# A change to a kernel

A Trainium2 kernel in Tile. Each change is traced through the code before it is run; then its result is given, and at the end why.

## The inputs

From the reference program:

~~~python
D_MODEL = 1024
BATCH = 1
SEQ = 512
DEPTH = 1
ATTN_HEADS = 8
ATTN_KV_HEADS = 2
ATTN_GROUP = ATTN_HEADS // ATTN_KV_HEADS
HEAD_DIM = 64
WINDOW = 128
BLOCK = 128
NUM_BUCKETS = 32
MAX_DISTANCE = 128
GLA_HEADS = 4
GLA_KEY_DIM = D_MODEL // 2
GLA_VAL_DIM = D_MODEL
GLA_HEAD_K = GLA_KEY_DIM // GLA_HEADS
GLA_HEAD_V = GLA_VAL_DIM // GLA_HEADS
GLA_GATE_RANK = 16
GLA_GATE_TAU = 16.0
GLA_CHUNK = 64
D_FF = -(-8 * D_MODEL // (3 * 256)) * 256
PLE_DIM = 256
EPS = 1e-6
SPLITS = (ATTN_HEADS * HEAD_DIM, ATTN_KV_HEADS * HEAD_DIM, ATTN_KV_HEADS * HEAD_DIM,
          GLA_KEY_DIM, GLA_KEY_DIM, GLA_VAL_DIM, GLA_GATE_RANK, GLA_VAL_DIM,
          D_MODEL, D_MODEL)
D_IN = (ATTN_HEADS * HEAD_DIM + 2 * ATTN_KV_HEADS * HEAD_DIM + 2 * GLA_KEY_DIM
        + 2 * GLA_VAL_DIM + GLA_GATE_RANK + 2 * D_MODEL)
kernel_name = "hybrid_swa_gla_gated_merge"
_first_inputs = setup_inputs
_narrow_inputs = setup_inputs
~~~

The reference program's inputs, by name, type and shape:

~~~text
x: float32 [1, 512, 1024]
p: float32 [1, 1, 512, 256]
w_in: float32 [1, 1024, 5904]
w_gk2: float32 [1, 16, 512]
b_gk: float32 [1, 512]
sinks: float32 [1, 8]
rel_table: float32 [32, 8]
w_proj_attn: float32 [1, 512, 1024]
w_proj_gla: float32 [1, 1024, 1024]
gla_norm: float32 [1, 256]
w_out: float32 [1, 1024, 1024]
norm_mix: float32 [1, 1024]
norm_ffn: float32 [1, 1024]
w_ffn_in: float32 [1, 1024, 5632]
w_ffn_out: float32 [1, 2816, 1024]
norm_ple: float32 [1, 1024]
w_ple_gate: float32 [1, 1024, 1024]
w_ple: float32 [1, 256, 1024]
norm_final: float32 [1024]
~~~

## The kernel

This version passes the check below. Parts that the changes do not touch are left out, as marked.

~~~python
from contextlib import ExitStack, nullcontext
from itertools import chain
import concourse.bass as bass
import concourse.tile as tile
from concourse import mybir
from concourse.masks import make_identity
from concourse._compat import with_exitstack
F32 = mybir.dt.float32
F32R = mybir.dt.float32r
U8 = mybir.dt.uint8
AF = mybir.ActivationFunctionType
ALU = mybir.AluOpType
AX = mybir.AxisListType
P = 128
S = 512
D = 1024
NT = S // P
KD = D // P
EPS = 1e-6
SMALL = (16, 8, 4, 2, 1)
NB = 384
NEG = -1e30
C_QA, C_KA, C_VA = 0, 512, 640
C_QG, C_KG, C_VG = 768, 1280, 1792
C_GK, C_OG, C_GA, C_GG = 2816, 2832, 3856, 4880
D_FF = 2816
# ... lines 27 to 53 left out
):
# ... lines 55 to 62 left out
    cpool = ctx.enter_context(tc.tile_pool(name="cpool", bufs=1))
    big = ctx.enter_context(tc.tile_pool(name="big", bufs=16))
    wp = ctx.enter_context(tc.tile_pool(name="wp", bufs=4))
    tp = ctx.enter_context(tc.tile_pool(name="tp", bufs=8))
    sm = ctx.enter_context(tc.tile_pool(name="sm", bufs=4))
    psum = ctx.enter_context(tc.tile_pool(name="psum", bufs=8, space=bass.MemoryType.PSUM))
    dram = ctx.enter_context(tc.tile_pool(name="dram", bufs=1, space=bass.MemoryType.DRAM))
    ALL = slice(None)
    def tok(t):
        return slice(t * P, (t + 1) * P)
    def a8(name, shape=(P, 4, S), dt=F32):
        return big.tile(list(shape), dt, tag="a8", name=name)
    def t2(name, shape=(P, 512), dt=F32):
        return tp.tile(list(shape), dt, tag="t2", name=name)
    def bank(name):
        return psum.tile([P, 512], F32, tag="ps", name=name)
    class Split:
        def __init__(self, name, n=KD):
            self.hi = [a8(f"{name}_h{i}", dt=F32R) for i in range(-(-n // 4))]
            self.lo = [a8(f"{name}_l{i}", dt=F32R) for i in range(-(-n // 4))]
        def part(self, i, *at):
            return self.hi[i][(ALL,) + at], self.lo[i][(ALL,) + at]
        def rows(self, k):
            return self.part(k // 4, k % 4, ALL)
        def tile(self, k, t):
            return self.part(k // 4, k % 4, tok(t))
    def split(dst, src, scale=None, eng=nc.vector):
        hi, lo = dst
        if scale is None:
            ins = nc.scalar.copy(hi, src)
            eng.tensor_tensor(out=lo, in0=src, in1=hi.bitcast(F32), op=ALU.subtract)
        else:
            ins = nc.scalar.activation(hi, src, AF.Copy, scale=scale)
            nc.vector.scalar_tensor_tensor(
                out=lo, in0=src, scalar=scale, in1=hi.bitcast(F32), op0=ALU.mult, op1=ALU.subtract
            )
        return ins.ins
    def mm3(ps, l, r, first, last, more=False):
        kw = dict(skip_group_check=True) if more else {}
        nc.tensor.matmul(ps, lhsT=l[0], rhs=r[0], start=first, stop=False, **kw)
        nc.tensor.matmul(ps, lhsT=l[0], rhs=r[1], start=False, stop=False, **kw)
        nc.tensor.matmul(ps, lhsT=l[1], rhs=r[0], start=False, stop=last, **kw)
# ... lines 105 to 113 left out
    def u_quad(name, mat, c0):
        units.append((name, None, [[((ALL,), mat[:, 4 * kh : 4 * kh + 4, c0 : c0 + 256])] for kh in range(2)]))
    def u_rows(name, mat, k0, n, c0, ncol=512, per=2):
        for u in range(n // per):
            k = k0 + per * u
            units.append((f"{name}{u}", (per, ncol), [((ALL,), mat[:, k : k + per, c0 : c0 + ncol])]))
    for u in range(4):
        ks = slice(2 * u, 2 * u + 2)
        units.append(
            (
                f"v0{u}",
# ... lines 125 to 131 left out
    u_rows("v2", wk, 0, KD, C_VG + 512, 256, 4)
    units.append(("ka", (KD, 128), [((ALL,), wk[:, :, C_KA : C_KA + 128])]))
    u_rows("v1", wk, 0, KD, C_VG)
    for i in range(2):
        for kh in range(2):
            pieces = []
            for g in range(2):
                c0 = C_QA + (4 * g + 2 * i) * 64
                pieces.append(((ALL, ALL, slice(128 * g, 128 * g + 128)), wk[:, 4 * kh : 4 * kh + 4, c0 : c0 + 128]))
            units.append((f"qa{i}{kh}", (4, 256), pieces))
    for i in range(4):
        u_quad(f"qk{i}", wk, C_QG + 256 * i)
    for i in range(4):
        u_quad(f"og{i}", wk, C_OG + 256 * i)
    for i in range(4):
        u_rows(f"ga{i}", wk, 0, KD, C_GA + 256 * i, 256, 4)
        units.append(
            (
                f"pa{i}",
# ... lines 151 to 157 left out
        u_rows(f"pg{i}", wpg, 0, KD, 256 * i, 256, 4)
    for i in range(2):
        u_rows(f"wo{i}", wo, 0, KD, 512 * i)
    for i in range(2):
        u_rows(f"pl{i}", wpl, 0, 2, 512 * i)
    FFN = ((0, 8), (8, 8), (16, 6))
    for gi, (f0, nf) in enumerate(FFN):
        for i in range(nf // 2):
            u_quad(f"fg{gi}{i}", wfi, (f0 + 2 * i) * P)
            u_quad(f"fu{gi}{i}", wfi, D_FF + (f0 + 2 * i) * P)
        for i in range(2):
            u_rows(f"fo{gi}{i}", wfo, f0, nf, 512 * i)
    GATE = ((0, 512, 2), (512, 256, 4), (768, 256, 4))
    for i, (c0, ncol, per) in enumerate(GATE):
        u_rows(f"gt{i}", wpgt, 0, KD, c0, ncol, per)
    class Weights:
        RAW, WS, SUMS, AHEAD = 4, 2, 5, 2
        POOL = ("qk",)
        def __init__(self):
            self.raw, self.whole, self.sums, self.ready = [], [], {}, []
            self.pos = 0
            self.after = None
            self.loads, self.parts = [], []
            for name, shape, pieces in units:
                if shape is None:
                    self.loads += [None] * (len(self.loads) % 2)
                first = len(self.loads)
                if shape is None:
                    self.loads += [(f"{name}r{kh}", (4, 256), src) for kh, src in enumerate(pieces)]
                    self.parts += [(f"{name}.{j}", ("cols", j), first) for j in range(4)]
                else:
                    self.loads.append((f"{name}r", shape, pieces))
                    self.parts.append((name, ("all", 0), first))
        def load_to(self, i):
            while len(self.raw) <= min(i, len(self.loads) - 1):
                n = len(self.raw)
                if n % 2 == 0:
                    self.whole.append(wp.tile([P, 2, 1024], F32, tag="raw", name=f"raw{n // 2}", bufs=self.RAW // 2))
                if self.loads[n] is None:
                    self.raw.append(None)
                    continue
                name, (kt, ncol), pieces = self.loads[n]
                t = self.whole[-1][:, n % 2, 0 : kt * ncol].rearrange("p (k c) -> p k c", k=kt)
                for dst, src in pieces:
                    self.dma = nc.sync.dma_start(t[dst], src)
                self.raw.append(t)
        def sums_to(self, i):
            for name, (kind, j), r in self.parts[: i + 1]:
                if kind == "all" or j or r in self.sums:
                    continue
                def sub(out, a, b, op=ALU.subtract, eng=nc.gpsimd):
                    with tc.issue_after(self.after) if self.after else nullcontext():
                        eng.tensor_tensor(out=out, in0=a, in1=b, op=op)
                self.load_to(r + 1)
                s31, s24 = self.sums[r] = [wp.tile([P, 2, 4, P], F32, tag="ws", name=f"{name}s{i}", bufs=self.WS) for i in range(2)]
                w = self.whole[r // 2]
                at = lambda o, step: bass.AP(tensor=w.tensor, offset=w.offset + o, ap=[list(w.ap[0]), [step, 2], [256, 4], [1, P]])
                sub(s31, at(0, 1024 + P), at(P, 0), eng=nc.vector)
                sub(s24[:, 0], s31[:, 1], self.raw[r][:, :, 0:P], ALU.add)
                sub(s24[:, 1], self.raw[r + 1][:, :, 0:P], s24[:, 0])
        def split_to(self, i):
            while len(self.ready) <= min(i, len(self.parts) - 1):
                n = len(self.ready)
                name, (kind, j), r = self.parts[n]
                self.load_to(r + 1 if kind == "cols" else r)
                shape = {"all": self.loads[r][1], "cols": (1 if j == 3 else 2, 4, P)}[kind]
                w = tuple(wp.tile([P, *shape], F32R, tag=f"w{x}", name=f"{name}_{x}") for x in "hl")
                at = lambda *k: (w[0][(ALL,) + k], w[1][(ALL,) + k])
                if kind == "all" and name[:2] == "gt":
                    kt, ncol = shape
                    raw = self.raw[r]
                    for k in range(kt):
                        split(at(k), raw[:, k, :], scale=gple[:, int(name[3:]) * kt + k, :])
                elif name[:2] == "qa":
                    src = self.raw[r].rearrange("p k (g e d) -> p k e g d", g=2, e=2)
                    for i in range(2):
                        split(tuple(x[:, :, tok(i)].rearrange("p k (g d) -> p k g d", g=2) for x in w), src[:, :, i])
                elif kind == "all":
                    split(w, self.raw[r], eng=nc.gpsimd if name == "v01" else nc.vector)
                elif j == 0 and name[:2] not in self.POOL:
                    split(w, self.whole[r // 2].rearrange("p h (k c) -> p h k c", k=4)[:, :, :, 0:P])
                elif j == 0:
                    for kh in range(2):
                        split(at(kh), self.raw[r + kh][:, :, 0:P], eng=nc.gpsimd if kh else nc.vector)
                elif j == 3:
                    split(at(0), self.raw[r + 1][:, :, P:], eng=nc.gpsimd if name[:2] in self.POOL else nc.vector)
                else:
                    self.sums_to(n)
                    split(w, self.sums[r][2 - j])
                self.ready.append(w)
                self.load_to(r + self.RAW)
        def take(self, name, ahead=AHEAD):
            assert self.parts[self.pos][0] == name, (self.parts[self.pos][0], name)
            self.split_to(self.pos + ahead)
            if ahead:
                self.sums_to(self.pos + self.SUMS)
            self.pos += 1
            return self.ready[self.pos - 1]
    W = Weights()
    def aside(dst, src):
        with tc.issue_after(W.dma.ins):
            nc.sync.dma_start(dst, src)
    ident = cpool.tile([P, P], F32, name="ident")
    make_identity(nc, ident)
    mhalf = cpool.tile([P, 1], F32, name="mhalf")
    nc.gpsimd.memset(mhalf, -0.5)
    junk = cpool.tile([P, 512], mybir.dt.bfloat16, name="junk")
    def gain_tile(dst, g):
        nc.gpsimd.dma_start(dst, g.rearrange("(o d) -> o d", o=1).broadcast_to([P, D]))
        return [(dst, ALL)]
    def rsqrt(a, name):
        r = sm.tile([P, 1], F32, tag="rstd", name=name)
        return r, nc.gpsimd.tensor_tensor(out=r, in0=a, in1=mhalf, op=ALU.pow)
    def mean_eps(ss, n, name, eps=EPS):
        r = sm.tile([P, 1], F32, tag="ms", name=name)
        nc.vector.tensor_scalar(out=r, in0=ss, scalar1=1.0 / n, scalar2=eps, op0=ALU.mult, op1=ALU.add)
        return r
    def add_mean(ss, n, rest, name):
        r = sm.tile([P, 1], F32, tag="ms2", name=name)
        nc.vector.scalar_tensor_tensor(out=r, in0=ss, scalar=1.0 / n, in1=rest, op0=ALU.mult, op1=ALU.add)
        return r
    def norm_a(src, gain, xn, name):
        s2 = sm.tile([P, 2], F32, tag="s2", name=name)
        for i in range(2):
            nc.scalar.activation(junk, src[:, i * 512 : (i + 1) * 512], AF.Square, accum_out=s2[:, i : i + 1])
        m = add_mean(s2[:, 1:2], D, mean_eps(s2[:, 0:1], D, name + "m"), name + "n")
        r, ins = rsqrt(m, name + "r")
        for g, cs in gain:
            nc.vector.scalar_tensor_tensor(out=xn[:, cs], in0=src[:, cs], scalar=r, in1=g, op0=ALU.mult, op1=ALU.mult)
        return ins
    x0 = [a8(f"x0_{i}", (P, 2, D)) for i in range(2)]
    xn = a8("xn0", (P, 2, D))
    raw = [a8(f"hr{kh}") for kh in range(2)]
    g8 = t2("g8", (KD, P))
    first = nc.sync.dma_start(x0[0][:, 0, 0:512], x[tok(0), 0:512])
    nc.scalar.dma_start(x0[0][:, 0, 512:1024], x[tok(0), 512:1024])
    nc.scalar.dma_start(g8, norm_mix.rearrange("(k d) -> k d", d=P))
    for t in range(1, NT):
        with tc.issue_after(first.ins):
            W.load_to(min(2 * t - 1, 3))
        with tc.issue_after(W.dma.ins):
            first = nc.sync.dma_start(x0[t // 2][:, t % 2, :], x[tok(t), :])
    ones = t2("ones", (P, 512), mybir.dt.bfloat16)
    nc.vector.memset(ones, 1.0)
    idle = bank("idle")
    def warm(n):
        for _ in range(n):
            ins = nc.tensor.matmul(idle, lhsT=ones[:, 0:P], rhs=ones, start=True, stop=True)
        return ins.ins
    gmix = cpool.tile([P, KD, 1], F32, name="gmix")
    ps = bank("gT")
    with tc.issue_after(warm(5)):
        ins = nc.tensor.transpose(out=ps[:, 0:KD], in_=g8, identity=ident[0:KD, 0:KD])
    nc.vector.tensor_copy(gmix[:, :, 0], ps[:, 0:KD])
    with tc.issue_after(ins.ins):
        warm(6)
    class HQuads(Split):
        def sums(self):
            (r11, r12), (r21, r22) = ((r[:, :, 0:256], r[:, :, 256:512]) for r in raw)
            self.t = {}
            for x, o, a, b in (("t1", r11, r11, r12), ("t3", r12, r22, r12), ("t2", r22, r22, r11), ("t4", r21, r21, r22)):
                self.t[x] = a8(f"h_{x}", (P, 2, 4, 256), F32R)
                minus = x == "t3"
                nc.vector.tensor_tensor(out=o, in0=a, in1=b, op=ALU.add if minus else ALU.subtract)
                split((self.t[x][:, 0], self.t[x][:, 1]), o, scale=-1.0 if minus else None)
                yield
        def q(self, x):
            if x[0] == "t":
                return self.t[x][:, 0], self.t[x][:, 1]
            return self.part(int(x[1]) - 1, ALL, slice(256 * (int(x[2]) - 1), 256 * int(x[2])))
    hT = HQuads("h")
    kv = a8("kv", (P, 2, 512))
    k_aT = kv[:, 0, :]
    v_a = kv[:, 1, :].rearrange("p (t d) -> p t d", t=NT)
    v_g = [a8(f"v_g{i}", (P, NT, 512)) for i in range(2)]
    gple = cpool.tile([P, KD, 1], F32, name="gple")
    gk_low = cpool.tile([P, NT, 16], F32, name="gk_low")
    def n0a(t):
        src, dst, name = x0[t // 2][:, t % 2, :], xn[:, t % 2, :], f"n0_{t}"
        s2 = sm.tile([P, 2], F32, tag="s2", name=name)
        nc.scalar.activation(junk, src[:, 0:512], AF.Square, accum_out=s2[:, 0:1])
        if t:
            sq = nc.scalar.activation(junk, src[:, 512:1024], AF.Square, accum_out=s2[:, 1:2])
        else:
            sq = nc.vector.scalar_tensor_tensor(
                out=dst[:, 512:1024], in0=src[:, 512:1024], scalar=1.0, in1=src[:, 512:1024],
                op0=ALU.mult, op1=ALU.mult, accum_out=s2[:, 1:2],
            )
        m = add_mean(s2[:, 1:2], D, mean_eps(s2[:, 0:1], D, name + "m"), name + "n")
        r, _ = rsqrt(m, name + "r")
        nc.vector.tensor_scalar_mul(dst[:, 0:512], src[:, 0:512], r)
        return nc.scalar.activation(dst[:, 512:1024], src[:, 512:1024], AF.Copy, scale=r).ins
    def n0b(t):
        for half in range(2):
            ps = bank(f"n0_{t}t{half}")
            for j in range(4):
                nc.tensor.transpose(out=ps[:, tok(j)], in_=xn[:, t % 2, tok(half * 4 + j)], identity=ident)
            dst = raw[half][:, :, tok(t)]
            nc.vector.tensor_tensor(
                out=dst, in0=ps.rearrange("p (j t) -> p j t", j=4),
                in1=gmix[:, 4 * half : 4 * half + 4, :].broadcast_to([P, 4, P]), op=ALU.mult,
            )
            ins = split(hT.part(half, ALL, tok(t)), dst)
        return ins
    def tok_mms(ps, w, lhs, t, k0, nk, ncol, first, last):
        for k in range(nk):
            mm3(
                ps[:, :ncol],
                lhs.tile(k0 + k, t),
                (w[0][:, k, :], w[1][:, k, :]),
                first and k == 0,
                last and k == nk - 1,
            )
    def v0_evac(t, ps):
        nc.scalar.copy(v_a[:, t, :], ps[:, 0:128])
        nc.vector.tensor_copy(v_g[1][:, t, 256:512], ps[:, 128:384])
        return nc.vector.tensor_copy(gk_low[:, t, :], ps[:, 384:400]).ins
    with tc.issue_after(n0a(0)):
        W.split_to(0)
    with tc.issue_after(n0b(0)):
        n0a(1)
        W.split_to(1)
    us = []
    for t in range(NT):
        ps = bank(f"v0ps{t}")
        for u in range(4):
            if t == 0:
                us.append(W.take(f"v0{u}", 0))
            tok_mms(ps, us[u], hT, t, 2 * u, 2, 400, u == 0, u == 3)
            if u == 0 and t + 2 < NT:
                last = n0a(t + 2)
            if u == 3 and t + 1 < NT:
                n0b(t + 1)
            if t == NT - 1 and u >= 1:
                with tc.high_priority(offset=1000):
                    W.split_to(W.pos + u - 1)
        done = v0_evac(t, ps)
    bgk = cpool.tile([P, 4], F32, name="bgk")
    glag = cpool.tile([P, 2], F32, name="glag")
    sink = cpool.tile([P, 8], F32, name="sink")
    nsink = cpool.tile([P, 8], F32, name="nsink")
    rt = cpool.tile([32, 8], F32, name="rt")
# ... lines 400 to 413 left out
    nbgk = cpool.tile([P, 4], F32, name="nbgk")
    masks = cpool.tile([P, 6, 32], U8, name="masks")
    with tc.issue_after(done):
        nc.vector.tensor_copy(rts, rt.unsqueeze(1).broadcast_to([32, 16, 8]))
        nc.vector.tensor_scalar_mul(glag, glag, 0.5)
        nc.vector.tensor_scalar_mul(nsink, sink, -1.0)
        nc.vector.tensor_scalar_mul(nbgk, bgk, -1.0)
        nc.vector.tensor_copy(masks, mraw)
    def tok_inner(name, lhs, k0, nk, ncol, evac, per=2):
        nu = nk // per
        pss = [bank(f"{name}ps{t}") for t in range(NT)]
        for u in range(nu):
            w = W.take(f"{name}{u}")
            for t in range(NT):
                tok_mms(pss[t], w, lhs, t, k0 + per * u, per, ncol, u == 0, u == nu - 1)
                if u == nu - 1:
                    evac(t, pss[t])
                if t % 2:
                    yield
    def tok_outer(name, lhs, k0, nk, ncol, evac, per=2, order=(0, 1, 2, 3)):
        nu = nk // per
        ws = [W.take(f"{name}{u}", 0) for u in range(nu)]
        for t in order:
            ps = bank(f"{name}ps{t}")
            for u in range(nu):
                tok_mms(ps, ws[u], lhs, t, k0 + per * u, per, ncol, u == 0, u == nu - 1)
                if u == nu - 1:
                    evac(t, ps)
                if t == order[-1]:
                    W.split_to(W.pos + u)
                if u % 2:
                    yield
    def fm_mms(ps, w, cols, rhs, k0, nk, first, last):
        for k in range(nk):
            mm3(ps, (w[0][:, k, cols], w[1][:, k, cols]), rhs.rows(k0 + k), first and k == 0, last and k == nk - 1)
    def quad_pair(name, act, c, evac):
        pa, pb, pc = (bank(f"{name}p{x}") for x in "abc")
        H = (slice(0, 256), slice(256, 512))
        def product(ps, w, i, x, first=True):
            hi, lo = act.q(x)
            for k in range(4):
                mm3(ps, (w[0][:, i, k, :], w[1][:, i, k, :]), (hi[:, k, :], lo[:, k, :]), first and k == 0, k == 3, not first)
        def add(out, a, b):
            with tc.high_priority(offset=1000):
                nc.vector.tensor_tensor(out=out, in0=a, in1=b, op=ALU.add)
        def copy(out, a):
            with tc.high_priority(offset=1000):
                nc.scalar.copy(out, a)
        part = t2(f"{name}u"), t2(f"{name}v")
        p1, u2, u3, u4 = (part[i // 2][:, H[i % 2]] for i in range(4))
        run = pa[:, H[0]]
        w = W.take(f"{name}.0")
        product(run, w, 0, "b11")
        copy(p1, run)
        product(pb[:, H[0]], w, 1, "b21")
        add(c[0][:, H[0]], pb[:, H[0]], p1)
        yield
        w = W.take(f"{name}.1")
        product(run, w, 0, "t2", False)
        copy(u2, run)
        product(pc[:, H[0]], w, 1, "b22")
        add(u4, pc[:, H[0]], u2)
        yield
        w = W.take(f"{name}.2")
        product(run, w, 0, "t3", False)
        copy(u3, run)
        product(pb[:, H[1]], w, 1, "t1")
        add(c[0][:, H[1]], pb[:, H[1]], u4)
        evac(0)
        add(c[1][:, H[1]], pb[:, H[1]], u3)
        yield
        w = W.take(f"{name}.3")
        product(run, w, 0, "t4", False)
        copy(c[1][:, H[0]], run)
        evac(1)
        yield
    def fm_pair(name, act, evac):
        pss = [bank(f"{name}p{x}") for x in "ab"]
        for kh in range(2):
            w = W.take(f"{name}{kh}")
            for e in range(2):
                fm_mms(pss[e], w, tok(e), act, 4 * kh, 4, kh == 0, kh == 1)
                if kh:
                    evac(e, pss[e])
                yield
    def drive(stream, other=None, rate=1):
        for _ in stream:
            if other is not None:
                for _ in range(rate):
                    next(other, None)
    drive(tok_inner("v2", hT, 0, KD, 256, lambda t, ps: nc.scalar.copy(v_g[1][:, t, 0:256], ps[:, 0:256]), 4))
    ps = bank("bias_ps")
    nc.tensor.matmul(ps[:, 0:NB], lhsT=rts.rearrange("b r h -> b (r h)"), rhs=oh[0:32, 0:NB], start=True, stop=True)
    bv = t2("bv")
    nc.vector.tensor_tensor(out=bv[:, 0:NB], in0=ps[:, 0:NB], in1=band[:, 0:NB], op=ALU.add)
    bvd = dram.tile([16, 8, NB], F32, name="bvd")
    nc.gpsimd.dma_start(bvd.rearrange("r h u -> (r h) u"), bv[:, 0:NB])
    bias = a8("bias", (P, 8, 256))
    for a in range(P // 16):
        bsrc = bass.AP(tensor=bvd.tensor, offset=bvd.offset + 127 - 16 * a, ap=[[8 * NB - 1, 16], [NB, 8], [1, 256]])
        nc.gpsimd.dma_start(bias[16 * a : 16 * a + 16], bsrc)
    qa = a8("qa")
    qs = []
    k4 = a8("k4", (P, 4, 512), F32R)
    ks, kl = [k4[:, g, :] for g in range(2)], [k4[:, 2 + g, :] for g in range(2)]
    half = (slice(0, 64), slice(64, 128))
    for g in range(2):
        nc.gpsimd.memset(kl[g][half[1 - g]].bitcast(F32), 0.0)
    def stack_k():
        for g in range(2):
            split((ks[g][half[g]], kl[g][half[g]]), k_aT[half[g]], eng=nc.gpsimd)
            nc.sync.dma_start(ks[g][half[1 - g]].bitcast(F32), ks[g][half[g]].bitcast(F32))
    def stack_q(i):
        if not qs:
            qs.extend(a8(f"qs{g}", dt=F32R) for g in range(2))
        t = slice(2 * i, 2 * i + 2)
        for g in range(2):
            q = qa[half[g], t, P:]
            split((qs[g][half[g], t, P:], q.bitcast(F32R)), q, eng=nc.gpsimd if g else nc.vector)
            nc.sync.dma_start(qs[g][half[1 - g], t, P:].bitcast(F32), q)
    def attn_proj():
        w = W.take("ka")
        ps = bank("kaps")
        for kh in range(2):
            fm_mms(ps, (w[0][:, 4 * kh : 4 * kh + 4], w[1][:, 4 * kh : 4 * kh + 4]), ALL, hT, 4 * kh, 4, kh == 0, kh == 1)
            if kh:
                nc.scalar.copy(k_aT, ps)
                stack_k()
            yield
        yield from tok_inner("v1", hT, 0, KD, 512, lambda t, ps: nc.scalar.copy(v_g[0][:, t, :], ps))
    def attn_q():
        for i in range(2):
            yield from fm_pair(f"qa{i}", hT, lambda e, ps: nc.scalar.copy(qa[:, 2 * i + e, :], ps))
            stack_q(i)
    G, E = a8("G"), a8("E")
# ... lines 549 to 578 left out
    vd = dram.tile([2, P, NT * 512], F32, name="vd")
    decay = log_decay()
    ap = attn_proj()
    for _ in range(4):
        next(ap)
    aside(vd[1], v_g[1].rearrange("p t d -> p (t d)"))
    drive(ap, decay, 2)
    for _ in decay:
        pass
    aside(vd[0], v_g[0].rearrange("p t d -> p (t d)"))
    Gd = dram.tile([P, 4 * S], F32, name="Gd")
    aside(Gd, G.rearrange("p h t -> p (h t)"))
    drive(attn_q(), hT.sums())
    oaT = Split("oa", 0)
    oaT.hi, oaT.lo = qs[:1], qs[1:]
    s_all = a8("s_all", (P, 2, 4, 256))
    def attention():
# ... lines 596 to 598 left out
        def spans(n):
            nk = 1 if n == 0 else 2
            return nk, nk * P, (n + 1 - nk)
        def scores(j):
# ... lines 603 to 606 left out
            for pair in range(2):
# ... lines 608 to 618 left out
                nc.vector.scalar_tensor_tensor(
                    out=s[:, 2 * pair : 2 * pair + 2, :], in0=ps[:, :, :w], scalar=0.125, in1=bias[:, hs, 256 - w : 256],
                    op0=ALU.mult, op1=ALU.add,
                )
            mx = sm.tile([P, 4], F32, tag="mx", name=f"mx{j}")
            nc.vector.tensor_reduce(out=mx, in_=s, axis=AX.X, op=ALU.max, negate=True)
            sk = sink[:, 4 * g : 4 * g + 4]
            nm = sm.tile([P, 4], F32, tag="nm", name=f"nm{j}")
            nc.vector.tensor_tensor(out=nm, in0=mx, in1=nsink[:, 4 * g : 4 * g + 4], op=ALU.min)
            dl = sm.tile([P, 4], F32, tag="dl", name=f"dl{j}")
            nc.vector.tensor_tensor(out=dl, in0=sk, in1=nm, op=ALU.add)
            es = sm.tile([P, 4], F32, tag="es", name=f"es{j}")
            nc.scalar.activation(es, dl, AF.Exp)
            su = sm.tile([P, 4], F32, tag="su", name=f"su{j}")
            for a in range(4):
                nc.scalar.activation(s[:, a, :], s[:, a, :], AF.Exp, bias=nm[:, a : a + 1], accum_out=su[:, a : a + 1])
            de = sm.tile([P, 4], F32, tag="de", name=f"de{j}")
            nc.vector.tensor_add(de, su, es)
            rd = sm.tile([P, 4], F32, tag="rd", name=f"rd{j}")
# ... lines 638 to 640 left out
        def transposes(j):
            n, g = items[j]
            nk, w, kb = spans(n)
            s = s_all[:, j % 2, :, :w]
            pTs[j] = []
            for b in range(nk):
                pst = bank(f"pt{j}{b}")
                for a in range(4):
                    nc.tensor.transpose(out=pst[:, tok(a)], in_=s[:, a, tok(b)], identity=ident)
                pT = t2(f"pT{j}{b}")
                nc.scalar.copy(pT, pst)
                pTs[j].append(pT)
        def values(j):
            n, g = items[j]
# ... lines 655 to 663 left out
            if g:
                split(oaT.part(0, ALL, tok(n)), pov[n].rearrange("p (t q) -> p t q", t=4))
        for j in range(len(items) + 1):
            if j < len(items):
                scores(j)
                yield
# ... lines 670 to 678 left out
    sild = dram.tile([8, P, 512], F32, name="sild")
    def gla_qk():
        for i in range(4):
            yield from quad_pair(f"qk{i}", hT, [kq[i % 2][:, e, 1 - i // 2, :] for e in range(2)], lambda e: None)
    def gla_gate(pairs):
        gw = a8(f"gw{pairs[0]}")
        for i in pairs:
            c = [gw[:, 2 * (i % 2) + e, :] for e in range(2)]
            def evac(e):
                aside(sild[2 * i + e], c[e])
            yield from quad_pair(f"og{i}", hT, c, evac)
    att = attention()
    drive(gla_qk(), att)
    drive(gla_gate((0, 1)), att)
    TAU = -1.0 / 16.0
    ogd = dram.tile([8, P, 512], F32, name="ogd")
    Gs = {}
    def load_decay(h):
        Gs[h] = t2(f"G{h}")
        aside(Gs[h], Gd[:, 512 * h : 512 * h + 512])
# ... lines 699 to 701 left out
    def gla_head(h):
        both, G_ = kq[h // 2][:, h % 2], Gs.pop(h)
        k_, q_ = both[:, 0], both[:, 1]
        own = a8(f"own{h}", (P, 2, 1024))
# ... lines 706 to 709 left out
        dsc = sm.tile([P, NT, 32], F32, tag="dsc", bufs=2, name=f"dsc{h}")
        nc.gpsimd.memset(dsc, 0.0)
        nc.gpsimd.memset(sc, 0.0)
        Z = {}
        def prep(b):
# ... lines 715 to 726 left out
        def small(i, l, r):
            ps = bank(f"lv{h}_{i}")[:, 0 : NT * 32].rearrange("p (c t) -> p c t", c=NT)
            for c in range(NT):
                for b in range(0, P, 32):
                    at = slice(c * P + b, c * P + b + 32)
                    nc.tensor.matmul(ps[b : b + 32, c, :], lhsT=l[:, at], rhs=r[:, at], start=True, stop=True)
            nc.vector.copy_predicated(
                out=dsc, mask=masks[:, i, :].unsqueeze(1).broadcast_to([P, NT, 32]), data=ps
            )
# ... lines 736 to 762 left out
        dcy = sm.tile([P, NT], F32, tag="dcy", name=f"dcy{h}")
# ... lines 764 to 787 left out
        def update(c):
            pu = bank(f"u{h}{c}")
            nc.tensor.matmul(pu[:, 0:256], lhsT=kdt[:, tok(c)], rhs=v_[:, c, :], start=True, stop=True)
            new = sm.tile([P, 256], F32, tag="state", bufs=2, name=f"st{h}{c}")
            if c == 0:
                nc.scalar.copy(new, pu[:, 0:256])
            else:
                nc.vector.scalar_tensor_tensor(
                    out=new, in0=state[-1], scalar=dcy[:, c : c + 1], in1=pu[:, 0:256], op0=ALU.mult, op1=ALU.add
                )
            state.append(new)
        def output(c):
            po = bank(f"o{h}{c}")
            nc.tensor.matmul(po[:, 0:256], lhsT=sc[:, c, :], rhs=v_[:, c, :], start=True, stop=(c == 0))
            if c:
                nc.tensor.matmul(po[:, 0:256], lhsT=qd[:, tok(c)], rhs=state[c], start=False, stop=True)
            ss = sm.tile([P, 1], F32, tag="ss", name=f"os{h}{c}")
            nc.scalar.activation(junk[:, 0:256], po[:, 0:256], AF.Square, accum_out=ss)
            r, _ = rsqrt(mean_eps(ss, 256, f"om{h}{c}", EPS * P), f"or{h}{c}")
            nc.scalar.activation(v_[:, c, :], po[:, 0:256], AF.Copy, scale=r)
# ... lines 808 to 830 left out
        for j in range(2):
# ... lines 832 to 836 left out
            nc.vector.scalar_tensor_tensor(
                out=o, in0=ps, scalar=glag[:, j : j + 1], in1=sl[:, j, :], op0=ALU.mult, op1=ALU.mult
            )
            aside(ogd[k], o)
        yield
    def gla():
        live, h, age = [], 0, 0
        while live or h < 4:
            if h < 4 and (not live or age >= 7):
                live.append(gla_head(h))
                h, age = h + 1, 0
            for g in list(live):
                if next(g, "end") == "end":
                    live.remove(g)
            age += 1
            yield
    def times_gate(out, t, y, eng=nc.vector):
        eng.scalar_tensor_tensor(out=out, in0=t, scalar=1.0, in1=y, op0=ALU.add, op1=ALU.mult)
    mgd = dram.tile([4, 2, 2, P, 512], F32, name="mgd")
    def gates_a():
        for i in range(4):
            sgs = [gw[:, 2 * (i % 2) + e, :] for e in range(2)]
            yield from fm_pair(f"ga{i}", hT, lambda e, ps: nc.scalar.activation(sgs[e], ps, AF.Tanh, scale=0.5))
            w = W.take(f"pa{i}")
            for e in range(2):
                f = 2 * i + e
                ps = bank(f"yaps{f}")
                fm_mms(ps, w, tok(e), oaT, 0, 4, True, True)
                times_gate(sgs[e], sgs[e], ps)
                aside(mgd[i, 0, e], sgs[e])
                yield
    lin = chain(att, gla())
    drive(gla_gate((2, 3)), lin)
    gw = a8("gw")
    drive(gates_a(), lin)
    mx = Split("mx")
    def gates_g():
        for i in range(4):
            c = [t2(f"sgg{i}{e}") for e in range(2)]
            def evac(e, ps):
                nc.scalar.activation(c[e], ps, AF.Tanh, scale=0.5)
                aside(mgd[i, 1, e], c[e])
            yield from fm_pair(f"gg{i}", hT, evac)
    def og_splits():
        for i in range(2):
            o = a8(f"ogr{i}")
            aside(o, ogd[4 * i : 4 * i + 4].rearrange("k p t -> p k t"))
            for h in range(2):
                ks_ = slice(2 * h, 2 * h + 2)
                split(ogT.part(i, ks_, ALL), o[:, ks_, :])
                yield
    gg = gates_g()
    for _ in range(4):
        next(gg)
        next(lin, None)
    for _ in lin:
        pass
    ogT = Split("og")
    ogs = og_splits()
    drive(gg, ogs)
    for _ in ogs:
        pass
    for i in range(4):
# ... lines 900 to 902 left out
        c = [t2(f"yg{i}{e}") for e in range(2)]
        def evac(e, ps):
            times_gate(c[e], mg[:, 1, e], ps)
            nc.vector.tensor_tensor(out=c[e], in0=c[e], in1=mg[:, 0, e], op=ALU.add)
            split(mx.rows(2 * i + e), c[e])
        drive(fm_pair(f"pg{i}", ogT, evac))
    class Quads:
        def __init__(self, name):
            self.name = name
            self.qs = {x: a8(f"{name}_{x}", (P, 2, 4, 256), F32R) for x in ("b11", "b21", "b22", "t1", "t2", "t3", "t4")}
            self.banks = {}
        def q(self, x):
            return self.qs[x][:, 0], self.qs[x][:, 1]
        def transposes(self, xn, t):
            b = []
            for kh in range(2):
                ps = bank(f"{self.name}t{t}{kh}")
                for j in range(4):
                    nc.tensor.transpose(out=ps[:, tok(j)], in_=xn[:, tok(4 * kh + j)], identity=ident)
                b.append(ps)
            self.banks[t] = b
        def column(self, t):
            def put(x, src, scale=None):
                q = self.qs[x]
                split((q[:, 0, :, tok(t)], q[:, 1, :, tok(t)]), src.rearrange("p (k s) -> p k s", k=4), scale)
            def diff(x, a, b, minus=False):
                d = t2(f"{self.name}{x}{t}")
                nc.vector.tensor_tensor(out=d, in0=a, in1=b, op=ALU.add if minus else ALU.subtract)
                put(x, d, -1.0 if minus else None)
                return d
            (b11, b21), (b12, b22) = self.banks.pop(t), self.banks.pop(t + 2)
            put("b11", b11)
            put("b21", b21)
# ... lines 936 to 943 left out
    def xrow(t):
        return xr[t // 2][:, t % 2, :]
    for t in range(NT):
        nc.gpsimd.dma_start(xrow(t), x[tok(t), :])
    gffn = a8("gffn", (P, D))
    gffn = gain_tile(gffn, norm_ffn)
    pin = a8("pin", (P, NT, 256))
    nc.gpsimd.dma_start(pin, p.rearrange("(t p) d -> p t d", p=P))
    def add_x(i, then=None):
        def evac(t, ps):
            dst = xrow(t)[:, i * 512 : (i + 1) * 512]
            with tc.high_priority(offset=2000):
                nc.vector.scalar_tensor_tensor(out=dst, in0=ps, scalar=0.5, in1=dst, op0=ALU.mult, op1=ALU.add)
            if then is not None:
                then(t)
        return evac
    class Normed:
        def __init__(self, gain, name, order):
            self.gain, self.name, self.order = gain, name, order
            self.xn = a8(f"{name}xn", (P, 2, D))
            self.hT = Quads(name)
        def at(self, t):
            return self.xn[:, self.order.index(t) % 2, :]
        def then(self, t):
            with tc.high_priority(offset=2000):
                ins = norm_a(xrow(t), self.gain, self.at(t), f"{self.name}{t}").ins
            W.after = W.after or ins
            i = self.order.index(t)
            if i:
                self.done(self.order[i - 1])
            if i == 3:
                self.hT.column(0)
        def done(self, t):
            self.hT.transposes(self.at(t), t)
            if t == 3:
                self.hT.column(1)
    pT_ = a8("pT", (P, 2, 2, S), F32R)
    def p_transposed():
        for k in range(2):
            ps = bank(f"pt{k}")
            for t in range(NT):
                nc.tensor.transpose(out=ps[:, tok(t)], in_=pin[:, t, tok(k)], identity=ident)
            split((pT_[:, 0, k, :], pT_[:, 1, k, :]), ps)
            yield
    class PT:
        def tile(self, k, t):
            return pT_[:, 0, k, tok(t)], pT_[:, 1, k, tok(t)]
    drive(tok_inner("wo0", mx, 0, KD, 512, add_x(0)), p_transposed())
    h2 = Normed(gffn, "h2", (0, 2, 1, 3))
    drive(tok_outer("wo1", mx, 0, KD, 512, add_x(1, h2.then), order=h2.order))
    pwd = dram.tile([NT, P, D], F32, name="pwd")
    def p_proj():
        for i in range(2):
            def evac(t, ps):
                o = t2(f"pl{i}{t}o")
                nc.scalar.mul(o, ps, 0.5)
                aside(pwd[t, :, 512 * i : 512 * i + 512], o)
            yield from tok_inner(f"pl{i}", PT(), 0, 2, 512, evac)
    pp = p_proj()
    next(pp)
    next(pp)
    h2.done(NT - 1)
    drive(pp)
    xT = Split("xT")
    r3, part = {}, {}
    def x_half(i):
        for t in (0, 1, 2, 3):
            ps = bank(f"xt{i}{t}")
            for j in range(4):
                nc.tensor.transpose(out=ps[:, tok(j)], in_=xrow(t)[:, tok(4 * i + j)], identity=ident)
            split(xT.part(i, ALL, tok(t)), ps.rearrange("p (j t) -> p j t", j=4))
            ss = sm.tile([P, 1], F32, tag="s2", name=f"x{i}{t}s")
            nc.scalar.activation(junk, xrow(t)[:, 512 * i : 512 * i + 512], AF.Square, accum_out=ss)
            if i == 0:
                part[t] = cpool.tile([P, 1], F32, name=f"x3{t}")
                nc.vector.tensor_scalar(out=part[t], in0=ss, scalar1=4.0 / D, scalar2=4.0 * EPS, op0=ALU.mult, op1=ALU.add)
            else:
                m = add_mean(ss, D / 4, part[t], f"x{i}{t}m")
                r3[t] = cpool.tile([P, 1], F32, name=f"r3{t}")
                nc.gpsimd.tensor_tensor(out=r3[t], in0=m, in1=mhalf, op=ALU.pow)
            yield
    for gi, (f0, nf) in enumerate(FFN):
        act = Split(f"act{gi}", nf)
        def inner():
            for i in range(nf // 2):
                gs, us = ([t2(f"{x}{gi}{i}{e}") for e in range(2)] for x in "gu")
                def silu(e):
                    nc.scalar.activation(gs[e], gs[e], AF.Silu)
                def mult(e):
                    nc.vector.tensor_tensor(out=us[e], in0=us[e], in1=gs[e], op=ALU.mult)
                    split(act.rows(2 * i + e), us[e])
                yield from quad_pair(f"fg{gi}{i}", h2.hT, gs, silu)
                yield from quad_pair(f"fu{gi}{i}", h2.hT, us, mult)
        def add_x2(i):
            def evac(t, ps):
                dst = xrow(t)[:, 512 * i : 512 * i + 512]
                nc.vector.tensor_tensor(out=dst, in0=ps, in1=dst, op=ALU.add)
            return evac
        drive(inner())
        drive(tok_inner(f"fo{gi}0", act, 0, nf, 512, add_x2(0)))
        last_half = tok_inner(f"fo{gi}1", act, 0, nf, 512, add_x2(1))
        if gi < len(FFN) - 1:
            drive(last_half)
        else:
            drive(last_half, x_half(0), 1)
    yt = a8("yt", (P, 2, D))
    pw = [a8(f"pw{i}", (P, NT, 512)) for i in range(2)]
    for i in range(2):
        aside(pw[i], pwd.rearrange("t p d -> p t d")[:, :, 512 * i : 512 * i + 512])
    gfin = gain_tile(a8("gfin", (P, D)), norm_final)
    part2, rs = {}, {}
    def finish(t):
        y = yt[:, t % 2, :]
        nc.scalar.activation(y[:, 0:384], xrow(t)[:, 0:384], AF.Copy, scale=rs[t])
        nc.vector.tensor_scalar_mul(y[:, 384:1024], xrow(t)[:, 384:1024], rs[t])
        nc.sync.dma_start(out[tok(t), :], y)
    def ple_evac(i):
        c0, ncol, _ = GATE[i]
        def evac(t, ps):
            cs = slice(c0, c0 + ncol)
            xs = xrow(t)[:, cs]
            sg = t2(f"sgp{i}{t}")[:, :ncol]
            sig = nc.scalar.activation(sg, ps[:, :ncol], AF.Tanh, scale=r3[t])
            times_gate(sg, sg, pw[c0 // 512][:, t, c0 % 512 : c0 % 512 + ncol])
            nc.vector.tensor_tensor(out=xs, in0=xs, in1=sg, op=ALU.add)
            ss = sm.tile([P, 1], F32, tag="ss", name=f"nf{t}{i}s")
            nc.scalar.activation(junk[:, :ncol], xs, AF.Square, accum_out=ss)
            if i == 0:
                part2[t] = cpool.tile([P, 1], F32, name=f"nf{t}")
                nc.vector.tensor_scalar(out=part2[t], in0=ss, scalar1=1.0 / D, scalar2=EPS, op0=ALU.mult, op1=ALU.add)
            elif i == 1:
                nc.vector.scalar_tensor_tensor(
                    out=part2[t], in0=ss, scalar=1.0 / D, in1=part2[t], op0=ALU.mult, op1=ALU.add
                )
            else:
                m = add_mean(ss, D, part2[t], f"nf{t}m")
                r, _ = rsqrt(m, f"nf{t}r")
            nc.vector.tensor_tensor(out=xs, in0=xs, in1=gfin[0][0][:, cs], op=ALU.mult)
            if i == 2:
                if t:
                    with tc.issue_after(sig.ins):
                        finish(t - 1)
                rs[t] = r
                if t == NT - 1:
                    finish(t)
        return evac
    later = x_half(1)
    for i, (c0, ncol, per) in enumerate(GATE):
        if i == 0:
            drive(tok_inner(f"gt{i}", xT, 0, KD, ncol, ple_evac(i), per), later, 1)
        else:
            drive(tok_outer(f"gt{i}", xT, 0, KD, ncol, ple_evac(i), per))
_INS = [
    "x", "p", "w_in", "w_gk2", "b_gk", "sinks", "rel_table", "w_proj_attn", "w_proj_gla", "gla_norm",
    "w_out", "norm_mix", "norm_ffn", "w_ffn_in", "w_ffn_out", "norm_ple", "w_ple_gate", "w_ple", "norm_final",
]
def _shape_constants():
# ... lines 1101 to 1107 left out
    bucket = np.where(d < 16, d, np.minimum(large, 31))
    onehot = ((np.arange(32)[:, None] == bucket[None, :]) & valid[None, :]).astype(np.float32)
    band = np.repeat(np.where(valid, 0.0, NEG).astype(np.float32)[None, :], 8, axis=0)
    s = np.arange(P)[:, None]
    t = s // 32 * 32 + np.arange(32)[None, :]
    ms = [(s // (2 * b) == t // (2 * b)) & (s // b % 2 == 0) & (t // b % 2 == 1) for b in SMALL] + [s == t]
    masks = np.stack(ms, axis=1).astype(np.float32)
    return {"c_onehot": onehot, "c_band": band, "c_masks": np.ascontiguousarray(masks)}
def kernel(**inputs):
    import numpy as np
    import concourse.bacc as bacc
    from concourse.bass_utils import run_bass_kernel_spmd
    nc = bacc.Bacc("TRN2", target_bir_lowering=False, num_devices=1)
    arrays, args = {}, []
# ... lines 1122 to 1125 left out
    for name, a in arrays.items():
        args.append(nc.dram_tensor(name, a.shape, mybir.dt.from_np(a.dtype), kind="ExternalInput").ap())
    args.append(nc.dram_tensor("out", (1, S, D), F32, kind="ExternalOutput").ap())
    with tile.TileContext(nc) as tc:
        hybrid_layer(tc, *args)
    r = run_bass_kernel_spmd(nc, [arrays], core_ids=[0])
    return r.results[0]["out"]
~~~

## The check

Each version is built for the chip and then run in the instruction-level simulator with its race detector on. The run must end, and the outputs must be finite and agree with the reference within bounds. A version can fail by a data race, a semaphore race, a deadlock, NaN or inf, wrong values, a read of memory that it has not written, or a refusal by the build. The simulator fills memory that was never written with NaN and refuses most reads of bytes that still belong to an earlier tile. Tile gives a tile its slot at its first write; tiles of one tag take their slots in the order in which the code first writes them, while other ready work may be reordered; a deadlock over slots is found when the kernel is built.

## Change 1, to the kernel above

~~~diff
--- before.py
+++ after.py
@@ -188,10 +188,14 @@
                 else:
                     self.loads.append((f"{name}r", shape, pieces))
                     self.parts.append((name, ("all", 0), first))
+        def far(self, i):
+            return i < len(self.loads) and self.loads[i] is not None and self.loads[i][0][0] == "f"
         def load_to(self, i):
             while len(self.raw) <= min(i, len(self.loads) - 1):
                 n = len(self.raw)
-                if n % 2 == 0:
+                if n % 2 == 0 and self.far(n) and n // 2 % 3 == 0:
+                    self.whole.append(a8(f"raw{n // 2}", (P, 2, 1024)))
+                elif n % 2 == 0:
                     self.whole.append(wp.tile([P, 2, 1024], F32, tag="raw", name=f"raw{n // 2}", bufs=self.RAW // 2))
                 if self.loads[n] is None:
                     self.raw.append(None)
@@ -245,7 +249,7 @@
                     self.sums_to(n)
                     split(w, self.sums[r][2 - j])
                 self.ready.append(w)
-                self.load_to(r + self.RAW)
+                self.load_to(r + self.RAW + 2 * self.far(r + self.RAW + 2))
         def take(self, name, ahead=AHEAD):
             assert self.parts[self.pos][0] == name, (self.parts[self.pos][0], name)
             self.split_to(self.pos + ahead)
@@ -446,7 +450,15 @@
     def fm_mms(ps, w, cols, rhs, k0, nk, first, last):
         for k in range(nk):
             mm3(ps, (w[0][:, k, cols], w[1][:, k, cols]), rhs.rows(k0 + k), first and k == 0, last and k == nk - 1)
-    def quad_pair(name, act, c, evac):
+    def flush(late):
+        while late:
+            late.pop(0)()
+    def quad_pair(name, act, c, evac, late=None):
+        def done(e):
+            if late is None:
+                evac(e)
+            else:
+                late.append(lambda: evac(e))
         pa, pb, pc = (bank(f"{name}p{x}") for x in "abc")
         H = (slice(0, 256), slice(256, 512))
         def product(ps, w, i, x, first=True):
@@ -471,6 +483,7 @@
         w = W.take(f"{name}.1")
         product(run, w, 0, "t2", False)
         copy(u2, run)
+        flush(late)
         product(pc[:, H[0]], w, 1, "b22")
         add(u4, pc[:, H[0]], u2)
         yield
@@ -479,13 +492,14 @@
         copy(u3, run)
         product(pb[:, H[1]], w, 1, "t1")
         add(c[0][:, H[1]], pb[:, H[1]], u4)
-        evac(0)
+        done(0)
         add(c[1][:, H[1]], pb[:, H[1]], u3)
         yield
         w = W.take(f"{name}.3")
         product(run, w, 0, "t4", False)
         copy(c[1][:, H[0]], run)
-        evac(1)
+        flush(late)
+        done(1)
         yield
     def fm_pair(name, act, evac):
         pss = [bank(f"{name}p{x}") for x in "ab"]
@@ -1026,21 +1040,30 @@
         act = Split(f"act{gi}", nf)
         def inner():
             for i in range(nf // 2):
-                gs, us = ([t2(f"{x}{gi}{i}{e}") for e in range(2)] for x in "gu")
-                def silu(e):
+                gs = [t2(f"g{gi}{i}{e}") for e in range(2)]
+                us = []
+                def silu(e, gs=gs):
                     nc.scalar.activation(gs[e], gs[e], AF.Silu)
-                def mult(e):
+                def mult(e, i=i, gs=gs, us=us):
                     nc.vector.tensor_tensor(out=us[e], in0=us[e], in1=gs[e], op=ALU.mult)
                     split(act.rows(2 * i + e), us[e])
-                yield from quad_pair(f"fg{gi}{i}", h2.hT, gs, silu)
-                yield from quad_pair(f"fu{gi}{i}", h2.hT, us, mult)
+                yield from quad_pair(f"fg{gi}{i}", h2.hT, gs, silu, late)
+                us += [t2(f"u{gi}{i}{e}") for e in range(2)]
+                yield from quad_pair(f"fu{gi}{i}", h2.hT, us, mult, late)
         def add_x2(i):
             def evac(t, ps):
                 dst = xrow(t)[:, 512 * i : 512 * i + 512]
                 nc.vector.tensor_tensor(out=dst, in0=ps, in1=dst, op=ALU.add)
             return evac
-        drive(inner())
-        drive(tok_inner(f"fo{gi}0", act, 0, nf, 512, add_x2(0)))
+        stream, late = inner(), []
+        if gi == 0:
+            for _ in range(8):
+                next(stream)
+        with tc.manual_schedule(engines={nc.scalar.engine, nc.vector.engine, nc.gpsimd.engine}):
+            W.after = None
+            drive(stream)
+            flush(late)
+            drive(tok_inner(f"fo{gi}0", act, 0, nf, 512, add_x2(0)))
         last_half = tok_inner(f"fo{gi}1", act, 0, nf, 512, add_x2(1))
         if gi < len(FFN) - 1:
             drive(last_half)
~~~

### Trace

1. Hunks in diff order.
 - `far(i)`: a test on the load list, true for names starting with "f".
 - `load_to`: far pairs whose pair index is a multiple of 3 go to tag `a8` (16 slots) instead of `raw` (2 slots).
 - `split_to`: prefetch becomes `r + 6` when load `r + 6` is far.
 - `quad_pair`: `late`, `done` and `flush` defer evacuations. They touch the `t2` tiles `c[e]`; no PSUM bank changes.
 - FFN loop: `gs` and `us` are made separately, defaults bind them, and `late` is passed.
 - FFN loop: after 8 steps for gi = 0, ACT, DVE and POOL follow code order, and `W.after` becomes None.

2. Shape and space. `a8(f"raw..", (P, 2, 1024))` is 2·1024·4 = 8192 bytes per partition, and the default a8 tile is 4·512·4 = 8192. The slot size does not grow. The dtype is F32, and the tile is used through `self.whole` with the same indices as before. Each DMA writes into `t[dst]` before any split reads it, and both halves are loaded: `sums_to` calls `self.load_to(r + 1)` and so does `split_to` for "cols". Closed.

3. Can `self.loads[n]` be None at an even n? Padding is added by `[None] * (len(self.loads) % 2)`, so it lands only at odd indices. `far` tests for None anyway. Inside the FFN, the quad units add two loads each and the fo groups 4+4, 4+4 and 3+3, so no pair straddles a pad.

4. Raw ring. Let fg00 be pair m. Any three consecutive far pairs hold one a8 tile and two raw tiles. While pair q is split, loads run to pair q+3. If q is raw, then q+3 is raw and takes q's slot when q's splits and sums finish. If q is in a8, then q+1 and q+2 are the raw ones and q+3 takes an a8 slot. A late DMA delays the SP stream, and the splits that release pair q read loads issued before it. At the end, `far(r + 6)` turns false for gt loads and the reach returns to 4.

5. Does the a8 tag run out? An estimate with wo0 at load 60 (some units are left out, so parity is not certain) makes the first far a8 pair load 72, written at the split of wo12, before `xn` and the seven h2 quads. Live then: mx 4, xr 2, gffn, pT, raw and xn make 10, and the quads bring 17. The last quad must wait for one release. mx is last read by the wo1 matmuls. `column(0)` is called from the evacuation of the last t, after all those matmuls in code, and they do not need the quads. pin was released after `p_transposed`. The wait ends.

6. Can the a8 load itself be held, and with it `xn`? Ahead of it on SP is load 70, which needs the raw slot of wo12/wo13. That is released by wo13's split, which needs a `wh` slot freed by the wo0 matmuls. None of this reads `xn`. No cycle.

7. Middle of the FFN, gi = 1: xr 2, quads 7, act0 4 and two far tiles make 15; `act1` hi makes 16 and lo 17. The lo tile waits for act0, last read by fo01. `drive(last_half)` is coded before the next `inner()`, and its evacuations need only PSUM and `xrow`. At the last group, xr 2, act2 4, a far tile and xT 2 fit once the quads are released. Closed.

8. SP order of `aside` with the longer reach. It is tied to `W.dma`. In pl0, `take` splits up to fg00.0 (r = 70), so the last load is 76, pair 38, which needs pair 35 released, hence fg00.3 split. fg00.3 needs a `wh` slot of pl1, so pl1's matmuls must finish. These need PSUM banks freed by the `o` copies: pl0 and pl1 write 8 `o` tiles, and t2 has 8 slots. The column diffs are released by their splits and the later subtractions that read them. fg00.3 needs no t2 tile, so the asides follow. The older reach, load 74 with all pairs in two slots, waited on the same pair 35.

9. Deferred evacuation, values. In fg, `add(c[0][:, H[0]], ...)` and the H[1] add precede `done(0)`, and `flush` in step .3 runs `silu(0)`. `copy(c[1][:, H[0]], run)` precedes `done(1)`, and `silu(1)` runs in fu's step .1. `mult(0)` runs at fu .3 and `mult(1)` at the next quad's .1, each after its silu. The last one is closed by `flush(late)` before fo. The lambda binds `e` through `done`'s argument, and i, gs and us are defaults. `us += [...]` changes the same list that `mult` holds. `act` and `late` are read within the same gi. `late=None` falls through `while late`.

10. t2 slots under fixed order. First writes are u, gs0, v, gs1 in fg and u, us0, v, us1 in fu: 8 tiles. The next fg writes u, gs0, v, gs1. The old u, v and gs0 are released by the end of fu .3. The old gs1 is last read by `mult(1)`, coded in the next .1, while the new gs1 is first written in .2. Every release is coded before the write that needs it.

11. Fixed order and the `wh`/`wl` ring. At take n, `split_to(n + 2)` puts part n+2 into the slot of part n−2. The products of n−2 are already coded, and the copies they wait on come earlier on ACT and DVE. No later instruction on those engines is needed.

12. Fixed order and `ws`, the tightest place. At the take of the previous pair's .3 (position 4m−1), `sums_to(pos + 5)` reaches pair m+1, while `split_to` has reached only .1 of pair m. Both slots hold s31(m) and s24(m). The split .1 reads `sums[r][1]`, which is s24(m), and is coded just before. So s31(m+1) on DVE can take that slot. s24(m+1) on POOL needs s31(m)'s slot, released by split .2(m), coded at the next take on ACT and DVE. POOL stalls there, yet .2(m) needs only s31(m), already produced. A strict rotation would make DVE wait for its own later subtract, but allocation is from the free slots, so the order works.

13. `W.after = None` removes the ordering edge; `sub` then uses `nullcontext()`. The data dependencies of the sums stay tracked. POOL touches only SBUF operands here.

14. PSUM. The banks, the start flags and the reads of `pa`, `pb` and `pc` keep their sequence. The deferred work reads only SBUF. The Trainium skill requires two engines to stay apart by bank and quadrant, and the tracked same-bank order still covers each product and copy.

15. Weighing. No step ends in a fault. The riskiest new access is the first write of s31(m+1) under the fixed DVE order, closed by `split(w, self.sums[r][2 - j])` of part .1, which frees s24(m) first. The next is the 17th a8 tile, closed by the coded end of mx and act0. What remains is a slot deadlock in an uncounted corner. The forecast is that the version passes.

Verdict before the run: it passes the check (chance of passing: 77 in 100).

### Result

The version passed the check.

## Why change 1 passed

A near version deadlocked:

~~~text
DeadlockException: Deadlock detected!
Tile raw38_4652 (needed by I-4653, InstDMACopy from kernel.py::206) is waiting for a slot of tag 'raw' of pool 'wp' (bufs=2); all of that tag's slots are held by raw35_4412, raw37_4629.
Tile fg00u_4851 (needed by I-4869, InstTensorCopy from kernel.py::473) is waiting for a slot of tag 't2' of pool 'tp' (bufs=8); all of that tag's slots are held by pl00o_4725, pl01o_4734, pl02o_4743, pl03o_4752, pl10o_4804, pl11o_4813, pl12o_4822, pl13o_4831.
If the tiles on a line above must be live at the same time, raise bufs= for their tag or give some of them another tag.
  line 1146, in kernel: with tile.TileContext(nc) as tc:
~~~

From that version to this one:

~~~diff
--- before.py
+++ after.py
@@ -1041,11 +1041,13 @@
         def inner():
             for i in range(nf // 2):
-                gs, us = ([t2(f"{x}{gi}{i}{e}") for e in range(2)] for x in "gu")
-                def silu(e):
+                gs = [t2(f"g{gi}{i}{e}") for e in range(2)]
+                us = []
+                def silu(e, gs=gs):
                     nc.scalar.activation(gs[e], gs[e], AF.Silu)
-                def mult(e):
+                def mult(e, i=i, gs=gs, us=us):
                     nc.vector.tensor_tensor(out=us[e], in0=us[e], in1=gs[e], op=ALU.mult)
                     split(act.rows(2 * i + e), us[e])
                 yield from quad_pair(f"fg{gi}{i}", h2.hT, gs, silu, late)
+                us += [t2(f"u{gi}{i}{e}") for e in range(2)]
                 yield from quad_pair(f"fu{gi}{i}", h2.hT, us, mult, late)
         def add_x2(i):
@@ -1054,7 +1056,11 @@
                 nc.vector.tensor_tensor(out=dst, in0=ps, in1=dst, op=ALU.add)
             return evac
+        stream, late = inner(), []
+        if gi == 0:
+            for _ in range(8):
+                next(stream)
         with tc.manual_schedule(engines={nc.scalar.engine, nc.vector.engine, nc.gpsimd.engine}):
-            W.after, late = None, []
-            drive(inner())
+            W.after = None
+            drive(stream)
             flush(late)
             drive(tok_inner(f"fo{gi}0", act, 0, nf, 512, add_x2(0)))
~~~

The weakest place is the entry to the FFN.

All eight `aside(pwd[t, ...], o)` stores are tied to `W.dma`. Since the last t of `wo1`, where `W.split_to(W.pos + u)` in `tok_outer` splits `fg00.0` and `fg00.1`, that is the load into `raw38`. `raw38` needs the slot of `raw35`, which holds `fg00`; `raw36` is an a8 tile. `raw35` is free only after the splits of `fg00`, the last being `fg00.3`. That split is written in the take of `fg00.1`, after `copy(p1, run)`, which first writes `fg00u`. `fg00u` needs a t2 slot, and the pl tiles hold all eight until their stores run.

The near version traced this inside `tc.manual_schedule`, so ACT had to run the copy before the split. Its message names the two waits: `raw38` behind `raw35` and `raw37`, `fg00u` behind `pl00o` to `pl13o`. The link through ACT order comes from the code.

Here `for _ in range(8): next(stream)` traces `fg00` and `fu00`, four yields each, before the fixed order. The one copy and one subtraction of `fg00.3` may pass the waiting copy, `raw35` is freed, the load and stores run, and t2 empties.

The rule, from the code and message: under a fixed order, a slot must not depend on a later instruction of the same engine. The printed lines of the kernel before the change have no `manual_schedule`.

On a chip. No chip run of this version is shown, and a pass in the simulator leaves that open.

The trace in hindsight. Step 8 came nearest: it follows the stores through `raw38` and pair 35 to the split of `fg00.3`. It closes on "fg00.3 needs no t2 tile", which is true, but `copy(p1, run)` stands before that split and does need one. Only the eight free steps, listed in step 1 and not used in step 8, let the split pass. Step 10 counts t2 only between FFN tiles and leaves out the eight pl tiles at entry. Step 15 ranks the `ws` and a8 slots first and omits this place. One detail of step 8 is false: it is not the `take` in pl0 that splits `fg00.0` and reaches load 76, since `W.split_to(W.pos + u)` at the last t of `wo1` has already split up to `fg00.1`; the last load is 76 all the same. The build settles the slot doubts of steps 4 to 7 and 10 to 12 for this version. Step 5 partly rests on left-out lines, as it says.

To carry over. When part of a Tile kernel is moved to a fixed engine order, check at its first instructions which slots earlier code still holds, and whether freeing them needs an instruction written later on the same engine.
